# A change to a kernel

A Trainium2 kernel in raw Bass. Each change is traced through the code before it is run; then its result is given, and at the end why.

## The inputs

From the reference program:

~~~python
D_MODEL = 1024
BATCH = 1
SEQ = 256
DEPTH = 2
CHUNK = 64
EPS = 1e-6
HG_HEADS = 4
HG_DK = 128
HG_DV = 128
HG_WIDTH = HG_HEADS * HG_DV
SW_HEADS = 8
KV_HEADS = 2
GROUP = SW_HEADS // KV_HEADS
HEAD_DIM = 64
SW_WIDTH = SW_HEADS * HEAD_DIM
KV_WIDTH = KV_HEADS * HEAD_DIM
WINDOW = 128
W_CHUNKS = WINDOW // CHUNK
IN_WIDTH = 4 * HG_WIDTH + SW_WIDTH + 2 * KV_WIDTH + 2 * D_MODEL
D_FF = 3584
N_EXPERTS = 8
TOP_K = 2
N_DENSE = (DEPTH + 1) // 2
N_MOE = DEPTH // 2
PLE_DIM = 256
kernel_name = "hybrid_hgrn2_swa_moe_trunk"
_drawn_inputs = setup_inputs
def setup_inputs(seed: int = 0) -> dict:
    key = jax.random.key(seed)
    ks = jax.random.split(key, 24)
    f32 = jnp.float32
    def nrm(k, shape, fan_in):
        return jax.random.normal(k, shape, f32) * fan_in ** -0.5
    def gain(k, shape):
        return 1.0 + 0.02 * jax.random.normal(k, shape, f32)
    return {
        "x": jax.random.normal(ks[0], (BATCH, SEQ, D_MODEL), f32),
        "p": jax.random.normal(ks[1], (DEPTH, BATCH, SEQ, PLE_DIM), f32),
        "lb_logits": jax.random.normal(ks[2], (DEPTH, HG_WIDTH), f32),
        "g_mix": gain(ks[3], (DEPTH, D_MODEL)),
        "w_in": nrm(ks[4], (DEPTH, D_MODEL, IN_WIDTH), D_MODEL),
        "q_norm": gain(ks[5], (DEPTH, HEAD_DIM)),
        "k_norm": gain(ks[6], (DEPTH, HEAD_DIM)),
        "sinks": 0.5 * jax.random.normal(ks[7], (DEPTH, SW_HEADS), f32),
        "hgrn_norm": gain(ks[8], (DEPTH, HG_WIDTH)),
        "w_pa": nrm(ks[9], (DEPTH, HG_WIDTH, D_MODEL), HG_WIDTH),
        "w_pb": nrm(ks[10], (DEPTH, SW_WIDTH, D_MODEL), SW_WIDTH),
        "w_o": nrm(ks[11], (DEPTH, D_MODEL, D_MODEL), D_MODEL),
        "g_ffn": gain(ks[12], (DEPTH, D_MODEL)),
        "w_dense_gate": nrm(ks[13], (N_DENSE, D_MODEL, D_FF), D_MODEL),
        "w_dense_up": nrm(ks[14], (N_DENSE, D_MODEL, D_FF), D_MODEL),
        "w_dense_down": nrm(ks[15], (N_DENSE, D_FF, D_MODEL), D_FF),
        "w_router": nrm(ks[16], (N_MOE, D_MODEL, N_EXPERTS), D_MODEL),
        "w_moe_gate": nrm(ks[17], (N_MOE, N_EXPERTS, D_MODEL, D_FF), D_MODEL),
        "w_moe_up": nrm(ks[18], (N_MOE, N_EXPERTS, D_MODEL, D_FF), D_MODEL),
        "w_moe_down": nrm(ks[19], (N_MOE, N_EXPERTS, D_FF, D_MODEL), D_FF),
        "g_ple": gain(ks[20], (DEPTH, D_MODEL)),
        "w_ple_gate": nrm(ks[21], (DEPTH, D_MODEL, D_MODEL), D_MODEL),
        "w_ple_up": nrm(ks[22], (DEPTH, PLE_DIM, D_MODEL), PLE_DIM),
    }
def setup_inputs(seed=0):
    import zlib
    import numpy as np
    out = dict(_drawn_inputs(seed))
    spreads = {}
    factors = {'q_norm': 6.389, 'k_norm': 3.697, 'sinks': 8.0, 'g_ple': 8.0}
    for name, (base, spread) in spreads.items():
        noise = np.random.default_rng([zlib.crc32(name.encode()), seed]).standard_normal(out[name].shape)
        drawn = base * np.exp(spread * noise) if base else spread * noise
        out[name] = __import__('jax').numpy.asarray(drawn.astype(out[name].dtype))
    for name, factor in factors.items():
        out[name] = (out[name] * factor).astype(out[name].dtype)
    return out
~~~

## The kernel

This version passes the check below. Parts that the changes do not touch are left out, as marked.

~~~python
from contextlib import ExitStack
import concourse.bass as bass
from concourse import mybir
ALU = mybir.AluOpType
ACT = mybir.ActivationFunctionType
F32 = mybir.dt.float32
F32R = mybir.dt.float32r
I32 = mybir.dt.int32
U8 = mybir.dt.uint8
AX_X = mybir.AxisListType.X
P = 128
BANK = 512
EPS = 1e-6
CHUNK = 64
# ... lines 15 to 19 left out
TOP_K = 2
RAW_SLOTS = 6
# ... lines 22 to 25 left out
def build_trunk(nc, x_in, p_in, lb_logits, g_mix, w_in, q_norm, k_norm, sinks, hgrn_norm, w_pa, w_pb, w_o,
                g_ffn, w_dense_gate, w_dense_up, w_dense_down, w_router, w_moe_gate, w_moe_up, w_moe_down,
                g_ple, w_ple_gate, w_ple_up, out):
    _, SEQ, D = x_in.shape
# ... lines 30 to 33 left out
    EXPERTS = w_moe_gate.shape[1]
    TILES = SEQ // P
# ... lines 36 to 39 left out
    STEPS = D_FF // BANK
    EXTRA = 3
    ITEMS = EXPERTS + EXTRA + 1
# ... lines 43 to 47 left out
    F, Q, G, QA, KVA, I, GATES = range(7)
# ... lines 49 to 52 left out
    PER_STEP = 2 * KD * BANK // UNIT + BANK // P * D // UNIT
    G_UNITS = KD * BANK // UNIT
    D_UNITS = BANK // P * D // UNIT
    PER_ITEM = STEPS * PER_STEP
# ... lines 57 to 92 left out
    MOE = UP1 + 1
# ... lines 94 to 97 left out
    FIRST_PARTS = [(0, 0, 1), (0, 1, 1), (0, 2, 1), (0, 3, 1), (1, 0, 2), (1, 2, 2)]
# ... lines 99 to 107 left out
    def item_gate(s):
        return 0 if s == 0 else 2 * G_UNITS + (s - 1) * PER_STEP
# ... lines 110 to 113 left out
    with ExitStack() as ctx:
        def sb(name, shape, dt=F32):
            return ctx.enter_context(nc.sbuf_tensor(name, shape, dt))
        def sem(name):
            return ctx.enter_context(nc.semaphore(name))
# ... lines 119 to 126 left out
        arena = sb("arena", [P, 4096 + 3584 + 5120 + 1536 + 1280])
# ... lines 128 to 157 left out
        pick = qk_mem[:, 0:256].rearrange("p (t s) -> p t s", t=TILES)
# ... lines 159 to 162 left out
        column = sb("column", [P, P])
        LEVELS = [16, 8, 4, 2, 1]
        masks = sb("masks", [P, 1 + len(LEVELS), BLOCK], U8)
        int_a = toks[:, 0:P].bitcast(I32)
        int_b = toks[:, P:2 * P].bitcast(I32)
        sw_mask = sb("sw_mask", [P, 2 * P])
        before = sb("before", [P, EXPERTS, EXPERTS])
# ... lines 170 to 179 left out
        CHUNKS = [slice(c * CHUNK, (c + 1) * CHUNK) for c in range(P // CHUNK)]
        minus_half = sb("minus_half", [P, 32])
# ... lines 182 to 197 left out
        pair_a, pair_b = pairs_mem[:, 0], pairs_mem[:, 1]
        rank = sb("rank", [P, TILES, EXPERTS])
        chosen = sb("chosen", [P, TILES, EXPERTS])
        gate_w = sb("gate_w", [P, TILES, EXPERTS])
        top = sb("top", [P, TILES])
        place = sb("place", [P, TILES, EXPERTS])
# ... lines 204 to 212 stand in the diff
        sum_token = sb("sum_token", [P, 1], I32)
# ... lines 214 to 226 stand in the diff
        def last_act(a, part):
            return a[:, 2 * part:2 * part + 2, :].rearrange("p k (t c) -> p k t c", t=TILES)
        def last_act_ps(part):
# ... lines 230 to 234 left out
        first_filled = [sem(f"first{k}_filled") for k in range(UNIT // BANK - 1)]
# ... lines 236 to 246 left out
        vector_step = sem("vector_step")
# ... lines 248 to 256 left out
        gains_loaded = sem("gains_loaded")
        x_gained_ready = sem("x_gained_ready")
        counted = sem("counted")
# ... lines 260 to 265 stand in the diff
        slots_loaded = sem("slots_loaded")
        hT_high = sem("hT_high")
        hT_ready = sem("hT_ready")
# ... lines 269 to 321 left out
        routed = sem("routed")
        picks_ready = sem("picks_ready")
# ... lines 324 to 331 left out
        item_actT = sem("item_actT")
        item_y_done = sem("item_y_done")
# ... lines 334 to 340 stand in the diff
        p_transposed = sem("p_transposed")
        pT_high = sem("pT_high")
# ... lines 343 to 356 left out
        def _(sp):
            for t in range(TILES):
                sp.dma_start(x[:, t, :], x_in[0, t * P:(t + 1) * P, :]).then_inc(x_loaded[t], 16)
            def load_unit(n, source, items=0):
                if n >= RAW_SLOTS:
                    sp.wait_ge(low_ready, n - RAW_SLOTS + 1 + items * PER_ITEM)
                k = source.shape[1]
                dst = raw[:, n % RAW_SLOTS, :].rearrange("p (k n) -> p k n", k=k)
                sp.dma_start(dst, source).then_inc(raw_filled[n % RAW_SLOTS], 16)
# ... lines 366 to 370 left out
            sp.dma_start(sink_row[:, :, :], sinks.unsqueeze(0).to_broadcast([P, DEPTH, SW_HEADS])).then_inc(router_loaded, 16)
# ... lines 372 to 382 left out
            sp.wait_ge(routed, 1)
            count = sp.value_load(n_items_i[0:1, 0:1], min_val=EXPERTS, max_val=EXPERTS + EXTRA)
# ... lines 385 to 398 left out
        def _(pool):
            steps = [0]
            def link(ins):
                steps[0] += 1
                ins.then_inc(pool_step, 1)
                pool.wait_ge(pool_step, steps[0])
# ... lines 405 to 410 left out
            nc.gpsimd.iota(int_b, pattern=[[0, P]], base=0, channel_multiplier=1).then_inc(pool_constants, 1)
            def norm_rstd(n):
                pool.wait_ge(squares_ready, TILES * (n + 1))
                link(nc.gpsimd.tensor_scalar(meansq[:, :], sumsq[:, :], 1.0 / D, EPS, ALU.mult, ALU.add))
                nc.gpsimd.tensor_tensor(rstd[:, :], meansq[:, :], minus_half[:, 0:TILES], ALU.pow).then_inc(rstd_ready, 1)
# ... lines 416 to 419 left out
            def fetch_slots():
                pool.wait_ge(normed_ready, TILES)
                pool.dma_start(x_sum[0:SEQ, :].rearrange("(t p) d -> p t d", p=P), x[:, :, :]).then_inc(sums_stored, 16)
                pool.dma_start(x_sum[SEQ:SEQ + P, :], x[:, 0, :]).then_inc(sums_stored, 16)
                pool.dma_start(x_rows[0:SEQ, :].rearrange("(t p) d -> p t d", p=P), normed[:, :, :]).then_inc(rows_stored, 16)
                pool.dma_start(x_rows[SEQ:SEQ + P, :], normed[:, 0, :]).then_inc(rows_stored, 16)
# ... lines 426 to 456 stand in the diff
                    nc.gpsimd.memset(y_rows, 0.0).then_inc(item_y_ready, 2)
                norm_rstd(3 * layer + 1)
# ... lines 459 to 462 left out
        def _(act_e):
            split = [0]
            def keep_up(used, items=0, end=None):
                while split[0] < (used + SLOTS if end is None else min(used + SLOTS, end)):
                    n = split[0]
                    act_e.wait_ge(raw_filled[n % RAW_SLOTS], 16 * (n // RAW_SLOTS + 1) + items * (16 * PER_ITEM // RAW_SLOTS))
                    if n >= SLOTS:
                        act_e.wait_ge(units_used, n - SLOTS + 1 + items * PER_ITEM)
                    nc.scalar.activation(w_hi[:, n % SLOTS, :], raw[:, n % RAW_SLOTS, :], ACT.Copy).then_inc(high_ready, 1)
                    split[0] += 1
# ... lines 473 to 507 left out
            def mixer(layer):
                base = MIX_AT[layer]
                tasks = len(TASKS) * layer
                def take(c, dst, func, of_heads=False):
# ... lines 512 to 514 left out
                    for t in range(TILES):
# ... lines 516 to 518 left out
                        nc.scalar.activation(dst(t), src, func, scale=rstd[:, t:t + 1]).then_inc(proj_taken, 1)
# ... lines 520 to 625 left out
            def experts():
# ... lines 627 to 643 left out
                count = act_e.value_load(n_items_i[0:1, 0:1], min_val=EXPERTS, max_val=EXPERTS + EXTRA)
                with act_e.Fori(0, count) as t:
# ... lines 646 to 668 left out
                    for half in range(2):
# ... lines 670 to 672 left out
                        else:
                            act_e.wait_ge(units_used, t * PER_ITEM + MOE + PER_ITEM)
# ... lines 675 to 679 left out
            def embedding(layer, items=0):
# ... lines 681 to 693 left out
                else:
                    for piece, (t, half) in enumerate(PIECES):
                        if piece < 3:
                            act_e.wait_ge(out_pieces, 3 * PLE1_OUT + piece + 1)
                        else:
                            act_e.wait_ge(units_used, base + GATE_UNITS + items * PER_ITEM)
# ... lines 700 to 712 left out
            def first_high_part(part):
                n, k, count = FIRST_PARTS[part]
# ... lines 715 to 755 left out
        def _(dve):
            steps = [0]
            def link(ins):
                steps[0] += 1
                ins.then_inc(vector_step, 1)
                dve.wait_ge(vector_step, steps[0])
            split = [0]
            def keep_up(used, items=0, end=None):
                while split[0] < (used + SLOTS if end is None else min(used + SLOTS, end)):
                    n = split[0]
                    dve.wait_ge(high_ready, n + 1 + items * PER_ITEM)
                    nc.vector.tensor_tensor(w_lo[:, n % SLOTS, :], raw[:, n % RAW_SLOTS, :],
                                            w_hi[:, n % SLOTS, :].bitcast(F32), ALU.subtract).then_inc(low_ready, 1)
                    split[0] += 1
            def low(part, full, cols):
                return nc.vector.tensor_tensor(part[1][cols], full, part[0][cols].bitcast(F32), ALU.subtract)
            def first_constants():
                dve.wait_ge(pool_constants, 1)
                nc.vector.tensor_tensor(ident[:, :], int_a, int_b, ALU.is_equal).then_inc(vector_constants, 1)
                dve.wait_ge(params_transposed, 1)
                nc.vector.memset(sw_mask[:, :], 0.0)
                nc.vector.tensor_copy(params[:, 0:PARAM_ROWS], banks(TRB)[:, 0:PARAM_ROWS]).then_inc(params_ready, 1)
                dve.wait_ge(params_ready, 1)
            def bound_exponents():
# ... lines 780 to 783 left out
                nc.vector.tensor_tensor(lb_tmp[:, 2, :], l1, lb_tmp[:, 0, :], ALU.subtract).then_inc(lb_diffs, 1)
            def bounds():
# ... lines 786 to 788 left out
                link(nc.vector.tensor_tensor(lb_tmp[:, 4, :], lb_tmp[:, 1, :], lb_tmp[:, 3, :], ALU.mult))
                link(nc.vector.tensor_tensor(lb_tmp[:, 5, :], lb_tmp[:, 2, :], lb_tmp[:, 3, :], ALU.mult))
                link(nc.vector.tensor_tensor(lb_tmp[:, 5, :], lb_tmp[:, 4, :], lb_tmp[:, 5, :], ALU.add))
                nc.vector.tensor_tensor(lb[:, 0, :], lb_tmp[:, 4, :], lb_tmp[:, 4, :], ALU.subtract)
                link(nc.vector.tensor_tensor(lb[:, 1, :], lb_tmp[:, 5, :], lb_tmp[:, 4, :], ALU.subtract))
                link(nc.vector.tensor_scalar(lb_rest[:, :, :], lb[:, :, :], -1.0, 1.0, ALU.mult, ALU.add))
            def constants():
# ... lines 796 to 807 stand in the diff
                nc.vector.tensor_copy(column[:, :], int_a)
                link(nc.vector.tensor_tensor(later[:, :], int_a, int_b, ALU.is_gt))
                nc.vector.tensor_tensor(add_parts[:, :], ident[0:2 * EXPERTS, 0:EXPERTS], ident[0:2 * EXPERTS, EXPERTS:2 * EXPERTS], ALU.add)
                for own in BLOCKS:
                    nc.vector.tensor_copy(masks[own, 0, :], ident[own, own])
                link(nc.vector.tensor_tensor(int_a, int_a, int_b, ALU.bitwise_xor))
                for own in BLOCKS:
# ... lines 815 to 858 left out
            def weigh(layer, j):
# ... lines 860 to 863 left out
                nc.vector.tensor_tensor(ev[:, :, 1, :], ev[:, :, 1, :], qv[:, :, 1, :], ALU.mult).then_inc(level_ready, 1)
# ... lines 865 to 883 left out
            def head_means(heads, width, squares):
                link(nc.vector.reduce_sum(head_sumsq[:, 0:heads], squares, AX_X))
                nc.vector.tensor_scalar(head_meansq[:, 0:heads], head_sumsq[:, 0:heads], 1.0 / width, EPS,
                                        ALU.mult, ALU.add).then_inc(head_sums, 1)
# ... lines 888 to 898 left out
            def softmax_max(layer, a):
# ... lines 900 to 904 left out
                def own(values):
# ... lines 906 to 912 left out
                nc.vector.tensor_tensor(own(sw_sink), sink, own(sw_max), ALU.subtract).then_inc(sw_max_ready, 1)
            def attention_norm(layer, a):
# ... lines 915 to 921 left out
                nc.vector.tensor_tensor(of_task(qkv[:, t, 0:SW], a, HEAD_DIM),
# ... lines 923 to 925 left out
                                        ALU.mult).then_inc(yb_ready, 1)
            def mixer(layer):
# ... lines 928 to 969 left out
                nc.vector.tensor_scalar(qbT.rearrange("p (b h) t -> p b (h t)", b=2), ps[:, UP:TRB + 1:2, :],
                                        params[:, Q_GAIN + layer:Q_GAIN + layer + 1], HEAD_DIM ** -0.5,
                                        ALU.mult, ALU.mult).then_inc(qkT_ready, 1)
# ... lines 973 to 1020 left out
                def merged_low(g):
                    dve.wait_ge(mergedT_high, 4 * layer + g + 1)
                    low(hT, banks(g).rearrange("p (k t) -> p k t", k=2),
                        (slice(None), slice(2 * g, 2 * g + 2))).then_inc(mergedT_ready, 1)
                for piece, (t, half) in enumerate(PIECES):
# ... lines 1026 to 1033 left out
                    nc.vector.tensor_tensor(branch[:, t, a_cols], branch[:, t, a_cols], branch[:, t, b_cols],
                                            ALU.add).then_inc(merged_ready, 1)
# ... lines 1036 to 1042 left out
            def add_to_x(stage, bank, used, n, gain):
                for piece, (t, half) in enumerate(PIECES):
# ... lines 1045 to 1050 left out
                    nc.vector.tensor_tensor(xv, xv, banks(bank + 2 * t + half), ALU.add).then_inc(x_updated, 1)
            def gain_x(t):
                dve.wait_ge(gains_loaded, 16)
                dve.wait_ge(x_updated, 4 * WO1_OUT + 3 + t)
                nc.vector.tensor_tensor(x_gained[:, t, :], x[:, t, :], gain_rows, ALU.mult).then_inc(x_gained_ready, 1)
            def dense():
                dve.wait_ge(rstd_ready, 2)
                for s in range(STEPS):
                    keep_up(DENSE0 + item_up(s) + G_UNITS - 1)
                    dve.wait_ge(units_used, DENSE0 + item_up(s) + G_UNITS)
                    for t in range(TILES):
                        dve.wait_ge(silu_done, TILES * s + t + 1)
                        nc.vector.scalar_tensor_tensor(act[t], banks(6 + t), rstd[:, t:t + 1], act[t],
                                                       ALU.mult, ALU.mult).then_inc(act_ready, 1)
                    if s < STEPS - 1:
                        keep_up(DENSE0 + (item_down(s - 1) + D_UNITS - 1 if s else item_up(s) + G_UNITS))
                        for t in range(TILES):
                            dve.wait_ge(actT_high, TILES * s + t + 1)
                            low(innerT, banks(6 + t).rearrange("p (k t) -> p k t", k=4),
                                (slice(None), slice(None), slice(t * P, (t + 1) * P))).then_inc(actT_ready, 1)
                for part in range(2):
                    keep_up(DENSE0 + item_down(STEPS - 2) + part)
                    dve.wait_ge(actT_high, TILES * (STEPS - 1) + part + 1)
                    nc.vector.tensor_tensor(last_act(innerT[1], part), last_act_ps(part), last_act(innerT[0], part).bitcast(F32),
                                            ALU.subtract).then_inc(actT_ready, 1)
                keep_up(PLE0 - 2)
                add_to_x(DENSE_OUT, 0, PLE0, 2, PLE_GAIN)
            def route():
                e2 = [P, TILES, EXPERTS, EXPERTS]
                dve.wait_ge(logits_done, 1)
                nc.vector.tensor_copy(logit_parts, banks(GATE)[0:2 * EXPERTS, 0:SEQ]).then_inc(logits_copied, 1)
# ... lines 1082 to 1084 left out
                own = logits[:, :, :].unsqueeze(3).to_broadcast(e2)
                nc.vector.tensor_tensor(pair_a[:, :, :, :], other, own, ALU.is_gt)
                link(nc.vector.tensor_tensor(pair_b[:, :, :, :], other, own, ALU.is_equal))
                link(nc.vector.tensor_tensor(pair_b[:, :, :, :], pair_b[:, :, :, :],
                                             before[:, :, :].unsqueeze(1).to_broadcast(e2), ALU.mult))
                link(nc.vector.tensor_tensor(pair_a[:, :, :, :], pair_a[:, :, :, :], pair_b[:, :, :, :], ALU.add))
                link(nc.vector.reduce_sum(rank[:, :, :], pair_a[:, :, :, :], AX_X))
                nc.vector.tensor_scalar(chosen[:, :, :], rank[:, :, :], TOP_K - 0.5, None, ALU.is_lt).then_inc(chosen_ready, 1)
                gain_x(1)
                dve.wait_ge(places_done, 1)
# ... lines 1095 to 1109 stand in the diff
                link(nc.vector.tensor_tensor(gate_w[:, :, :], gate_w[:, :, :], chosen[:, :, :], ALU.mult))
                link(nc.vector.reduce_sum(top[:, :], gate_w[:, :, :], AX_X))
# ... lines 1112 to 1179 stand in the diff
                        keep_up(MOE + item_up(s) + G_UNITS - (s > 0), t)
                        dve.wait_ge(units_used, t * PER_ITEM + MOE + item_up(s) + G_UNITS)
# ... lines 1182 to 1201 stand in the diff
                        if s == STEPS - 1:
                            actT_low_part(s)
                        if s:
                            keep_up(MOE + item_down(s - 1) + D_UNITS - (s == STEPS - 1), t)
                    keep_up(MOE + PER_ITEM - D_UNITS, t)
                    dve.wait_ge(spread_ready, t + 1)
                    nc.vector.tensor_copy(slot_now[:, :], slot_next[:, :]).then_inc(slot_copied, 1)
                    for half in range(2):
                        dve.wait_ge(gatheredT_high, KD * (t + 1) + 4 * half + 4)
                        low(hT, banks(GATE + half).rearrange("p (k s) -> p k s", k=4),
# ... lines 1212 to 1217 stand in the diff
                        norm_low(5, PLE_GAIN + KD, range(0, 4))
                    dve.wait_ge(item_combined, piece + 1)
                    xv = x[:, tile, half * BANK:(half + 1) * BANK]
                    nc.vector.tensor_tensor(xv, xv, banks(2 * tile + half), ALU.add).then_inc(item_added, 1)
                split[0] -= PER_ITEM
                return count
            def split_p(layer):
                dve.wait_ge(pT_high, layer + 1)
                low(inner, banks(P_BANK[layer]), (slice(None), slice(0, PLE * TILES))).then_inc(pT_ready, 1)
            def embedding(layer, items=0):
# ... lines 1228 to 1237 left out
                for piece, (t, half) in enumerate(PIECES):
# ... lines 1239 to 1251 left out
                    nc.vector.tensor_tensor(x[:, t, cols], x[:, t, cols], ple_gate[:, t, cols], ALU.add).then_inc(x_updated, 1)
            def first_low_part(part):
                n, k, count = FIRST_PARTS[part]
# ... lines 1255 to 1259 left out
                nc.vector.tensor_tensor(w_lo[:, n, cols], raw[:, n, cols], w_hi[:, n, cols].bitcast(F32),
                                        ALU.subtract).then_inc(low_ready if (n, k) in FIRST_ENDS else first_low, 1)
# ... lines 1262 to 1288 left out
        def _(pe):
            def products(o, x_parts, x_cols, n, width, k, cols, first, last, items=0):
# ... lines 1291 to 1293 left out
                elif k == 0 or (n, k) in FIRST_ENDS:
                    pe.wait_ge(low_ready, n + 1 + items * PER_ITEM)
# ... lines 1296 to 1303 left out
            def mm(o, lhsT, rhs, start, stop):
                return nc.tensor.matmul(o, lhsT, rhs, start=start, stop=stop)
# ... lines 1306 to 1593 left out
            def route():
# ... lines 1595 to 1621 left out
                for own in CHUNKS:
                    last = mm(counts[own], ones[:, own], chosen[:, 1, :], False, True)
                last.then_inc(places_done, 1)
            def gather_first():
                pe.wait_ge(picks_ready, 1)
                for k in range(KD):
                    for t in range(TILES):
                        last = mm(banks(GATE, 2)[:, k * P:(k + 1) * P], normed[:, t, k * P:(k + 1) * P], pick[:, t, :],
# ... lines 1630 to 1640 stand in the diff
                   True, True).then_inc(item_combined, 1)
            def flip_summed_x(half):
                pe.wait_ge(item_added, 2 * half + 2)
                flip_half(x, NORM_BANK[2], half, x_transposed)
            def experts():
                route()
                ple_up_tile(1, [(0, 0), (0, 1)])
                pe.wait_ge(normed_ready, TILES)
# ... lines 1649 to 1655 stand in the diff
                    def step_product(first_unit, bank, first=False):
                        for k in range(KD):
                            if first and k % 4 == 0:
                                pe.wait_ge(gatheredT_ready, t * 2 + k // 4 + 1)
                            last = products(banks(bank), hT, columns(k, 0), MOE + first_unit + k // 4, BANK, k % 4,
                                            slice(0, BANK), k == 0, k == KD - 1, t)
# ... lines 1662 to 1672 left out
                    for s in range(STEPS):
                        if s:
                            pe.wait_ge(item_silu, t * STEPS + s)
                        step_product(item_gate(s), GATE, s == 0)
                        if s:
                            flip(s - 1)
# ... lines 1679 to 1687 stand in the diff
                                for half in range(2):
                                    last = down_tile(s - 1, k, half)
                                if k % 2:
# ... lines 1691 to 1710 left out
                pe.wait_ge(spread_ready, count)
                for piece, (t, half) in enumerate(PIECES):
                    pe.wait_ge(item_y_ready, count * 2 + 1 + half)
                    if piece == 3:
                        pe.wait_ge(gatheredT_ready, count * 2 + 2)
# ... lines 1716 to 1744 left out
            count = experts()
# ... lines 1746 to 1765 left out
~~~

## The check

Each version is built for the chip and then run in the instruction-level simulator with its race detector on. The run must end, and the outputs must be finite and agree with the reference within bounds. A version can fail by a data race, a semaphore race, a deadlock, NaN or inf, wrong values, a read of memory that it has not written, or a refusal by the build. The simulator fills memory that was never written with NaN and refuses most reads of bytes that still belong to an earlier tile.

## Change 1, to the kernel above

~~~diff
--- before.py
+++ after.py
@@ -204,9 +204,13 @@
         over = sb("over", [P, EXPERTS])
         over_before = sb("over_before", [P, EXPERTS])
         extra_of = sb("extra_of", [P, EXTRA, EXPERTS])
-        item_place = sb("item_place", [P, TILES, ITEMS])
-        slot_columns = sb("slot_columns", [P, TILES, 1 + ITEMS])
-        item_gate_w = slot_columns[:, :, 0:ITEMS]
+        slot_columns = sb("slot_columns", [P, TILES, 2])
+        slots = sb("slots", [P, ITEMS, 2])
+        entries = sb("entries", [P, TILES, TOP_K, 2])
+        codes = sb("codes", [P, TILES, TOP_K], I32)
+        code_max = sb("code_max", [P, TILES])
+        code_sum = sb("code_sum", [P, TILES])
+        code_base, code_over, code, first_code, first_gate = (pair_b[:, :, n, :] for n in range(5))
         slot_now = sb("slot_now", [P, 3])
         slot_next = sb("slot_next", [P, 3])
         slot_token = sb("slot_token", [P, 1], I32)
@@ -214,13 +218,14 @@
         pad_row = sb("pad_row", [P, 1])
         pad_now = sb("pad_now", [P, 1])
         pool_spare = sb("pool_spare", [P, 1])
-        item_expert = sb("item_expert", [P, ITEMS])
+        extra_expert = sb("extra_expert", [P, EXTRA])
         item_expert_i = sb("item_expert_i", [P, ITEMS], I32)
         n_items = sb("n_items", [P, 1])
         n_items_i = sb("n_items_i", [P, 1], I32)
         ps = ctx.enter_context(nc.psum_tensor("ps", [P, 8, BANK], F32))
         x_rows = nc.dram_tensor("x_rows", [SEQ + P, D], F32)
         x_sum = nc.dram_tensor("x_sum", [SEQ + P, D], F32)
+        slot_rows = nc.dram_tensor("slot_rows", [P * ITEMS, 2], F32)
         GATE, UP, TRA, TRB = 4, 5, 6, 7
         def banks(b, n=1):
             return ps[:, b:b + n, :].rearrange("p b n -> p (b n)")
@@ -260,6 +265,11 @@
         gates_ready = sem("gates_ready")
         rows_stored = sem("rows_stored")
         slots_done = sem("slots_done")
+        pads_written = sem("pads_written")
+        codes_ready = sem("codes_ready")
+        entries_ready = sem("entries_ready")
+        slot_rows_stored = sem("slot_rows_stored")
+        slot_rows_loaded = sem("slot_rows_loaded")
         tokens_ready = sem("tokens_ready")
         spare_written = sem("spare_written")
         slot_copied = sem("slot_copied")
@@ -334,7 +344,6 @@
         item_y_ready = sem("item_y_ready")
         sums_stored = sem("sums_stored")
         sum_token_ready = sem("sum_token_ready")
-        pads_ready = sem("pads_ready")
         x_summed = sem("x_summed")
         item_combined = sem("item_combined")
         item_added = sem("item_added")
@@ -426,31 +435,49 @@
                 pool.wait_ge(rows_stored, 32)
                 pool.wait_ge(sums_stored, 32)
                 nc.gpsimd.memset(pool_spare[:, :], 0.0).then_inc(spare_written, 1)
+                pool.wait_ge(codes_ready, 1)
+                pool.wait_ge(entries_ready, 1)
+                pool.wait_ge(slot_rows_stored, 16)
+                for t in range(TILES):
+                    for n in range(TOP_K):
+                        pool.wait_ge(spare_written, TOP_K * t + n + 1)
+                        nc.gpsimd.tensor_tensor(pool_spare[:, :], minus_half[:, 0:1], minus_half[:, 0:1],
+                                                ALU.add).then_inc(spare_written, 1)
+                        nc.gpsimd.indirect_dma_start(out=slot_rows[:, :], out_offset=bass.IndirectOffsetOnAxis(codes[:, t, n:n + 1], 0),
+                                                     in_=entries[:, t, n, :], in_offset=None).then_inc(slot_rows_stored, 16)
+                pool.wait_ge(slot_rows_stored, 16 + 16 * TILES * TOP_K)
+                pool.wait_ge(spare_written, TILES * TOP_K + 1)
+                nc.gpsimd.tensor_tensor(pool_spare[:, :], minus_half[:, 0:1], minus_half[:, 0:1], ALU.add).then_inc(spare_written, 1)
+                pool.dma_start(slots[:, :, :], slot_rows[:, :].rearrange("(s i) c -> s i c", i=ITEMS)).then_inc(slot_rows_loaded, 16)
+                spares = TILES * TOP_K + 2
                 pool.wait_ge(routed, 1)
                 count = pool.value_load(n_items_i[0:1, 0:1], min_val=EXPERTS, max_val=EXPERTS + EXTRA)
                 with pool.Fori(0, count) as t:
                     pool.wait_ge(item_y_ready, t * 2 + 2)
                     pool.wait_ge(sums_stored, t * 16 + 32)
                     pool.wait_ge(sum_token_ready, t + 1)
-                    pool.wait_ge(spare_written, t * 2 + 1)
+                    pool.wait_ge(spare_written, t * 2 + spares)
                     nc.gpsimd.tensor_tensor(pool_spare[:, :], minus_half[:, 0:1], minus_half[:, 0:1],
                                             ALU.add).then_inc(spare_written, 1)
                     nc.gpsimd.indirect_dma_start(out=x_sum[:, :], out_offset=bass.IndirectOffsetOnAxis(sum_token[:, 0:1], 0),
                                                  in_=y_rows, in_offset=None, compute_op=ALU.add).then_inc(sums_stored, 16)
                     pool.wait_ge(tokens_ready, t + 1)
-                    pool.wait_ge(spare_written, t * 2 + 2)
+                    pool.wait_ge(spare_written, t * 2 + spares + 1)
                     nc.gpsimd.tensor_tensor(pool_spare[:, :], minus_half[:, 0:1], minus_half[:, 0:1],
                                             ALU.add).then_inc(spare_written, 1)
                     nc.gpsimd.indirect_dma_start(out=x_slots, out_offset=None, in_=x_rows[:, :],
                                                  in_offset=bass.IndirectOffsetOnAxis(slot_token[:, 0:1], 0)).then_inc(slots_loaded, 16)
                 pool.wait_ge(sums_stored, count * 16 + 32)
-                pool.wait_ge(spare_written, count * 2 + 1)
+                pool.wait_ge(spare_written, count * 2 + spares)
                 nc.gpsimd.tensor_tensor(pool_spare[:, :], minus_half[:, 0:1], minus_half[:, 0:1], ALU.add).then_inc(spare_written, 1)
                 pool.dma_start(x[:, :, :], x_sum[0:SEQ, :].rearrange("(t p) d -> p t d", p=P)).then_inc(x_summed, 16)
             for layer in range(DEPTH):
                 norm_rstd(3 * layer)
                 heads_rstd(2 * layer, TILES * (SW_HEADS + KV_HEADS))
                 heads_rstd(2 * layer + 1, TILES * HEADS)
+                if layer == 0:
+                    pool.wait_ge(pads_written, 1)
+                    pool.dma_start(slot_rows[:, :].rearrange("(s i) c -> s i c", i=ITEMS), slots[:, :, :]).then_inc(slot_rows_stored, 16)
                 if layer:
                     pool.wait_ge(merged_transposed, 4 * DEPTH)
                     pool.dma_start(gain_rows, g_ffn[layer:layer + 1, :].to_broadcast([P, D])).then_inc(gains_loaded, 16)
@@ -796,12 +823,16 @@
                 keep_up(MIX0 + 1)
                 dve.wait_ge(router_high, 1)
                 nc.vector.tensor_tensor(router_parts[:, :, 1, :], router[:, :, :], router_parts[:, :, 0, :].bitcast(F32), ALU.subtract)
-                link(nc.vector.tensor_copy(slot_columns[:, 0, ITEMS:ITEMS + 1], int_b[:, 0:1]))
-                link(nc.vector.tensor_scalar(slot_columns[:, 0, ITEMS:ITEMS + 1], slot_columns[:, 0, ITEMS:ITEMS + 1], -float(SEQ), None, ALU.add))
-                nc.vector.tensor_scalar(slot_columns[:, 1, ITEMS:ITEMS + 1], slot_columns[:, 0, ITEMS:ITEMS + 1], float(P), None, ALU.add)
-                nc.vector.tensor_scalar(sum_token[:, :], slot_columns[:, 0, ITEMS:ITEMS + 1], 2.0 * SEQ, None,
-                                        ALU.add).then_inc(sum_token_ready, 1)
-                nc.vector.tensor_scalar(pad_row[:, :], slot_columns[:, 0, ITEMS:ITEMS + 1], float(SEQ), None, ALU.add)
+                link(nc.vector.tensor_copy(pad_row[:, :], int_b[:, 0:1]))
+                for t in range(TILES):
+                    nc.vector.tensor_scalar(slot_columns[:, t, 1:2], pad_row[:, :], float(t * P - SEQ), None, ALU.add)
+                    nc.vector.tensor_scalar(entries[:, t, :, 0], pad_row[:, :].to_broadcast([P, TOP_K]), float(t * P), None, ALU.add)
+                nc.vector.tensor_scalar(sum_token[:, :], pad_row[:, :], float(SEQ), None, ALU.add).then_inc(sum_token_ready, 1)
+                nc.vector.memset(slots[:, :, 1], 0.0)
+                nc.vector.tensor_scalar(slots[:, :, 0], pad_row[:, :].to_broadcast([P, ITEMS]), float(SEQ), None,
+                                        ALU.add).then_inc(pads_written, 1)
+                nc.vector.tensor_scalar(item_expert_i[:, 0:EXPERTS], int_a[:, 0:EXPERTS], 0, None, ALU.add)
+                nc.vector.memset(item_expert_i[:, EXPERTS:ITEMS], 0)
                 nc.vector.memset(sw_mask[0:CHUNK, 0:CHUNK], MASKED)
                 nc.vector.memset(sw_mask[0:CHUNK, 3 * CHUNK:4 * CHUNK], MASKED)
                 nc.vector.memset(sw_mask[CHUNK:P, 0:2 * CHUNK], MASKED)
@@ -1095,15 +1126,15 @@
                 place_ps = banks(TRA)[:, 0:TILES * EXPERTS].rearrange("p (t e) -> p t e", t=TILES)
                 count_ps = banks(TRA)[:, TILES * EXPERTS:(TILES + 1) * EXPERTS]
                 link(nc.vector.scalar_tensor_tensor(place[:, :, :], place_ps, 1.0, chosen[:, :, :], ALU.add, ALU.mult))
-                link(nc.vector.tensor_scalar(item_place[:, :, 0:EXPERTS], place[:, :, :], -1.0, None, ALU.add))
-                make_picks(slice(0, 1))
+                for t in range(TILES):
+                    last = nc.vector.tensor_scalar(pick[:, t, :], column[:, :], 1.0, place[:, t, 0:1], ALU.add, ALU.is_equal)
+                last.then_inc(picks_ready, 1)
                 link(nc.vector.reduce_max(top[:, :], logits[:, :, :], AX_X))
                 nc.vector.tensor_tensor(gate_w[:, :, :], logits[:, :, :], top[:, :].unsqueeze(2).to_broadcast([P, TILES, EXPERTS]),
                                         ALU.subtract).then_inc(top_ready, 1)
                 link(nc.vector.tensor_scalar(over[:, :], count_ps, P + 0.5, None, ALU.is_gt))
                 link(nc.vector.reduce_sum(n_items[:, :], over[:, :], AX_X))
                 nc.vector.tensor_scalar(n_items_i[:, :], n_items[:, :], float(EXPERTS), None, ALU.add).then_inc(counted, 1)
-                extra_places()
                 dve.wait_ge(counted, 1)
                 count = dve.value_load(n_items_i[0:1, 0:1], min_val=EXPERTS, max_val=EXPERTS + EXTRA)
                 dve.wait_ge(route_exps, TILES)
@@ -1112,68 +1143,75 @@
                 link(nc.vector.reciprocal(top[:, :], top[:, :]))
                 link(nc.vector.tensor_tensor(gate_w[:, :, :], gate_w[:, :, :],
                                              top[:, :].unsqueeze(2).to_broadcast([P, TILES, EXPERTS]), ALU.mult))
-                nc.vector.tensor_copy(item_gate_w[:, :, 0:EXPERTS], gate_w[:, :, :]).then_inc(gates_ready, 1)
-                extra_gates()
+                nc.vector.tensor_copy(slot_columns[:, :, 0:1], gate_w[:, :, 0:1]).then_inc(gates_ready, 1)
                 return count
-            def extra_places():
+            def place_codes():
+                tokens = [P, TILES, EXPERTS]
                 pa1 = pair_a[:, 0, :, :]
                 link(nc.vector.tensor_tensor(pa1, over[:, :].unsqueeze(1).to_broadcast([P, EXPERTS, EXPERTS]), before[:, :, :], ALU.mult))
                 link(nc.vector.reduce_sum(over_before[:, :], pa1, AX_X))
+                shift = pair_a[:, 1, 0, :]
+                link(nc.vector.scalar_tensor_tensor(code_base, column[:, 0:EXPERTS].unsqueeze(1).to_broadcast(tokens), 1.0 - ITEMS,
+                                                    chosen[:, :, :], ALU.add, ALU.mult))
+                nc.vector.scalar_tensor_tensor(code, place[:, :, :], float(ITEMS), code_base, ALU.mult, ALU.add)
+                link(nc.vector.scalar_tensor_tensor(shift, column[:, 0:EXPERTS], float(ITEMS * P - EXPERTS), over_before[:, :],
+                                                    ALU.add, ALU.subtract))
+                link(nc.vector.scalar_tensor_tensor(code_over, place[:, :, :], P + 0.5, shift.unsqueeze(1).to_broadcast(tokens),
+                                                    ALU.is_gt, ALU.mult))
+                link(nc.vector.tensor_tensor(code, code, code_over, ALU.subtract))
+                nc.vector.reduce_sum(code_sum[:, :], code, AX_X)
+                link(nc.vector.reduce_max(code_max[:, :], code, AX_X))
+                link(nc.vector.tensor_tensor(first_code, code, code_max[:, :].unsqueeze(2).to_broadcast(tokens), ALU.is_equal))
+                nc.vector.tensor_scalar(codes[:, :, 0], code_max[:, :], -1.0, None, ALU.add)
+                nc.vector.scalar_tensor_tensor(codes[:, :, 1], code_sum[:, :], -1.0, code_max[:, :], ALU.add,
+                                               ALU.subtract).then_inc(codes_ready, 1)
+            def place_gates():
+                link(nc.vector.tensor_tensor(first_gate, gate_w[:, :, :], first_code, ALU.mult))
+                nc.vector.reduce_sum(entries[:, :, 0, 1], first_gate, AX_X)
+                link(nc.vector.tensor_tensor(first_code, gate_w[:, :, :], first_gate, ALU.subtract))
+                nc.vector.reduce_sum(entries[:, :, 1, 1], first_code, AX_X).then_inc(entries_ready, 1)
+            def extras():
+                link(nc.vector.tensor_tensor(over[:, :], over[:, :], column[:, 0:EXPERTS], ALU.mult))
                 for r in range(EXTRA):
                     last = nc.vector.scalar_tensor_tensor(extra_of[:, r, :], over_before[:, :], float(r), over[:, :],
                                                           ALU.is_equal, ALU.mult)
                 link(last)
-                nc.vector.tensor_tensor(pair_a[:, :, 0:EXTRA, :], place[:, :, :].unsqueeze(2).to_broadcast([P, TILES, EXTRA, EXPERTS]),
-                                        extra_of[:, :, :].unsqueeze(1).to_broadcast([P, TILES, EXTRA, EXPERTS]), ALU.mult)
-            def extra_gates():
-                pairs = [P, TILES, EXTRA, EXPERTS]
-                extra = extra_of[:, :, :].unsqueeze(1).to_broadcast(pairs)
-                link(nc.vector.tensor_tensor(pair_b[:, :, 0:EXTRA, :], gate_w[:, :, :].unsqueeze(2).to_broadcast(pairs), extra, ALU.mult))
-            def extras():
-                nc.vector.memset(item_place[:, :, ITEMS - 1:ITEMS], -1.0)
-                link(nc.vector.reduce_sum(item_place[:, :, EXPERTS:ITEMS - 1], pair_a[:, :, 0:EXTRA, :], AX_X))
-                dve.wait_ge(slots_done, 1)
-                nc.vector.memset(item_gate_w[:, :, ITEMS - 1:ITEMS], 0.0)
-                nc.vector.reduce_sum(item_gate_w[:, :, EXPERTS:ITEMS - 1], pair_b[:, :, 0:EXTRA, :], AX_X)
-                nc.vector.tensor_scalar(item_place[:, :, EXPERTS:ITEMS - 1], item_place[:, :, EXPERTS:ITEMS - 1],
-                                        -1.0 - P, None, ALU.add)
-                nc.vector.memset(item_expert[:, :], 0.0)
-                link(nc.vector.tensor_tensor(pair_a[:, 0, 0:EXTRA, :], extra_of[:, :, :],
-                                             column[:, 0:EXPERTS].unsqueeze(1).to_broadcast([P, EXTRA, EXPERTS]), ALU.mult))
-                nc.vector.tensor_copy(item_expert[:, 0:EXPERTS], column[:, 0:EXPERTS])
-                link(nc.vector.reduce_sum(item_expert[:, EXPERTS:ITEMS - 1], pair_a[:, 0, 0:EXTRA, :], AX_X))
-                nc.vector.tensor_copy(item_expert_i[:, :], item_expert[:, :]).then_inc(routed, 1)
-                dve.wait_ge(routed, 1)
-            def make_picks(item):
-                for t in range(TILES):
-                    last = nc.vector.tensor_scalar(pick[:, t, :], column[:, :], item_place[:, t, item], None, ALU.is_equal)
-                last.then_inc(picks_ready, 1)
-            def take_slots(dst, item):
-                table = banks(TRB)
-                nc.vector.tensor_copy(dst[:, 0:1], table[:, item])
-                nc.vector.tensor_scalar(dst[:, 1:2], table[:, ITEMS:ITEMS + 1], float(SEQ), None, ALU.add)
-                return nc.vector.tensor_scalar(dst[:, 2:3], table[:, ITEMS:ITEMS + 1], float(SEQ - P), None, ALU.add)
+                link(nc.vector.reduce_sum(extra_expert[:, :], extra_of[:, :, :], AX_X))
+                nc.vector.tensor_copy(item_expert_i[:, EXPERTS:ITEMS - 1], extra_expert[:, :]).then_inc(routed, 1)
             def gathered_low(half):
                 dve.wait_ge(gatheredT_high, 4 * half + 4)
                 low(hT, banks(GATE + half).rearrange("p (k s) -> p k s", k=4),
                     (slice(None), slice(4 * half, 4 * half + 4), slice(0, P))).then_inc(gatheredT_ready, 1)
+            def first_slots():
+                dve.wait_ge(slots_done, 1)
+                table = banks(TRB)[:, 1:2]
+                nc.vector.tensor_copy(slot_now[:, 0:1], banks(TRB)[:, 0:1])
+                nc.vector.tensor_scalar(slot_now[:, 1:2], table, float(SEQ), None, ALU.add)
+                nc.vector.tensor_scalar(slot_now[:, 2:3], table, float(SEQ - P), None, ALU.add)
+                link(nc.vector.tensor_scalar(pad_now[:, :], table, 0.0, pad_row[:, 0:1], ALU.is_equal, ALU.mult))
+                link(nc.vector.scalar_tensor_tensor(slot_token[:, :], table, float(SEQ), pad_now[:, :], ALU.add, ALU.add))
             def experts():
                 count = route()
                 gathered_low(0)
                 keep_up(UP1)
                 gathered_low(1)
-                extras()
-                table = banks(TRB)[:, ITEMS:ITEMS + 1]
-                link(nc.vector.tensor_scalar(pad_now[:, :], table, 0.0, pad_row[:, 0:1], ALU.is_equal, ALU.mult))
-                nc.vector.scalar_tensor_tensor(slot_token[:, :], table, float(SEQ), pad_now[:, :], ALU.add, ALU.add)
-                link(take_slots(slot_now, slice(0, 1)))
                 keep_up(MOE - 1)
-                with dve.Fori(0, count) as t:
+                def item(t, first=False):
                     def actT_low_part(s):
                         dve.wait_ge(item_actT_high, t * STEPS + s + 1)
                         low(innerT, banks(TRA).rearrange("p (k t) -> p k t", k=4),
                             (slice(None), slice(None), slice(s % 2 * P, (s % 2 + 1) * P))).then_inc(item_actT, 1)
                     for s in range(STEPS):
+                        if first and s == 0:
+                            keep_up(MOE, t)
+                            first_slots()
+                        if first and s == 1:
+                            keep_up(MOE + item_gate(s), t)
+                            place_codes()
+                            keep_up(MOE + item_gate(s) + 1, t)
+                            place_gates()
+                            keep_up(MOE + item_gate(s) + 2, t)
+                            extras()
                         keep_up(MOE + item_gate(s) + G_UNITS, t)
                         if s:
                             actT_low_part(s - 1)
@@ -1182,20 +1220,17 @@
                         dve.wait_ge(item_silu, t * STEPS + s + 1)
                         nc.vector.scalar_tensor_tensor(act[s % 2], act[s % 2], slot_now[:, 0:1], banks(UP),
                                                        ALU.mult, ALU.mult).then_inc(item_act, 1)
-                        if s == 0:
-                            make_picks(bass.ds(t + 1, 1))
-                        if s == 2:
-                            dve.wait_ge(slots_done, t + 2)
+                        if s == 3:
+                            dve.wait_ge(slot_rows_loaded, 16)
                             dve.wait_ge(sums_stored, t * 16 + 48)
                             nc.vector.tensor_copy(sum_token[:, :], slot_token[:, :]).then_inc(sum_token_ready, 1)
-                            nc.vector.tensor_scalar(pad_now[:, :], banks(TRB)[:, ITEMS:ITEMS + 1], 0.0, pad_row[:, 0:1],
-                                                    ALU.is_equal, ALU.mult).then_inc(pads_ready, 1)
                             dve.wait_ge(sum_token_ready, t + 2)
-                            dve.wait_ge(pads_ready, t + 1)
-                            nc.vector.scalar_tensor_tensor(slot_token[:, :], banks(TRB)[:, ITEMS:ITEMS + 1], float(SEQ),
-                                                           pad_now[:, :], ALU.add, ALU.add).then_inc(tokens_ready, 1)
-                            take_slots(slot_next, bass.ds(t + 1, 1))
-                        if s == 3:
+                            token = slots[:, bass.ds(t + 1, 1), 0]
+                            nc.vector.tensor_copy(slot_token[:, :], token).then_inc(tokens_ready, 1)
+                            nc.vector.tensor_copy(slot_next[:, 0:1], slots[:, bass.ds(t + 1, 1), 1])
+                            nc.vector.tensor_copy(slot_next[:, 1:2], token)
+                            nc.vector.tensor_scalar(slot_next[:, 2:3], token, -float(P), None, ALU.add)
+                        if s == 4:
                             nc.vector.tensor_scalar(spread[:, 0:P], column[:, :], slot_now[:, 1:2], None, ALU.is_equal)
                             nc.vector.tensor_scalar(spread[:, P:2 * P], column[:, :], slot_now[:, 2:3], None,
                                                     ALU.is_equal).then_inc(spread_ready, 1)
@@ -1212,6 +1247,10 @@
                             (slice(None), slice(4 * half, 4 * half + 4), slice(0, P))).then_inc(gatheredT_ready, 1)
                     keep_up(MOE + PER_ITEM - 1, t)
                     dve.wait_ge(slot_copied, t + 1)
+                item(0, True)
+                split[0] -= PER_ITEM
+                with dve.Fori(1, count) as t:
+                    item(t)
                 dve.wait_ge(x_summed, 16)
                 for piece, (tile, half) in enumerate(PIECES):
                     if piece == 3:
@@ -1630,11 +1669,10 @@
                                   t == 0, t == TILES - 1)
                     if k % 4 == 3:
                         last.then_inc(gathered, 1)
-            def slot_table(columns_of):
+            def slot_table():
                 for n in range(TILES):
-                    for slots in CHUNKS:
-                        last = mm(banks(TRB)[slots, columns_of], pick[:, n, slots], slot_columns[:, n, columns_of],
-                                  n == 0, n == TILES - 1)
+                    for own in CHUNKS:
+                        last = mm(banks(TRB)[own, 0:2], pick[:, n, own], slot_columns[:, n, :], n == 0, n == TILES - 1)
                 last.then_inc(slots_done, 1)
             def spread_piece(t, half):
                 mm(banks(2 * t + half), spread[:, t * P:(t + 1) * P], y_rows[:, half * BANK:(half + 1) * BANK],
@@ -1649,7 +1687,7 @@
                 gather_first()
                 ple_up_tile(1, [(1, 0), (1, 1)])
                 pe.wait_ge(gates_ready, 1)
-                slot_table(slice(0, 1 + ITEMS, ITEMS))
+                slot_table()
                 pe.wait_ge(counted, 1)
                 count = pe.value_load(n_items_i[0:1, 0:1], min_val=EXPERTS, max_val=EXPERTS + EXTRA)
                 with pe.Fori(0, count) as t:
@@ -1679,9 +1717,7 @@
                         step_product(item_up(s), UP)
                         if s == 1:
                             pe.wait_ge(item_y_ready, t * 2 + 2)
-                            pe.wait_ge(picks_ready, t + 2)
                             pe.wait_ge(ple_up_taken, TILES)
-                            slot_table(slice(0, 1 + ITEMS))
                         if s:
                             pe.wait_ge(item_actT, t * STEPS + s)
                             for k in range(4):
~~~

### Trace

1. Hunks, in order.
 - Buffers: `item_place` and `item_expert` go. `slot_columns` shrinks to [P,2,2]. `slots` [P,12,2], `entries` [P,2,2,2], `codes` [P,2,2] I32, `code_max`, `code_sum` and `extra_expert` are new, with five views of `pair_b`.
 - DRAM `slot_rows` [1536,2] is new.
 - Semaphores: five are added and `pads_ready` goes.
 - Pool: four scatters into `slot_rows`, one reload, shifted `spare_written` counts, and a layer 0 pad store.
 - Vector constants: `pad_row`, `entries`, `slots` and `item_expert_i`.
 - `route`: picks for expert 0 only.
 - New: `place_codes`, `place_gates`, `first_slots`; `extras` is rewritten.
 - Vector item loop: item 0 is peeled; next-slot work moves to s=3 and spread to s=4.
 - PE: one two-column slot table in TRB, and no table in the loop.

2. Sizes. ITEMS = 8+3+1 = 12. Unit indices use `k // 4`, so UNIT = 2048, G_UNITS = 2, D_UNITS = 2, PER_STEP = 6, STEPS = 7 and PER_ITEM = 42. s=4 therefore exists. `slots` adds 96 bytes per partition and the other new buffers are tiny, while `item_place` and `item_expert` go, so space closes.

3. Does the code name the right row? `place` is the 1-based position times `chosen`. `code_base` = (e+1-12)·chosen and `code` = 12·place + base = 12(place-1)+e+1.
 - First slot of expert 0: 1, row 0. Place 128 of expert 7: 1532, row 1531.
 - Place 129 of expert e: `code_over` = e+1536-8-over_before. The result is 9+over_before, row 8+r, which is slot 0 of item 8+r.
 - An unchosen entry has place 0, base 0, over 0, hence code 0.
 - The two chosen codes are distinct and positive, so max gives one and sum minus max gives the other. Both have 1 subtracted.
 - All are integers far below 2^24. Rows stay under 1536.

4. Ordering inside `place_codes`. `code` is not linked, but `shift` after it is, and the Trainium skill's ScalarE and TensorE pages give the Vector queue as strict FIFO. The link on the later instruction closes the read of `code`. `reduce_sum` into `code_sum` precedes the linked `reduce_max` likewise. `shift` is `pair_a[:, 1, 0, :]`, disjoint from `pa1`. All of `code`'s elements are written before the reductions. The unseen definition of `pairs_mem` leaves open whether it shares bytes with a buffer live in item 0.

5. Gates. `first_code` is one-hot at the larger code. `first_gate` and its sum go to `entries[:, :, 0, 1]`; gate minus first goes to the second. That matches `codes` 0 and 1. `first_code` is overwritten after its reader is linked. `entries_ready` sits on the last writer, and the token halves were written in `constants` on the same engine.

6. Pads and tokens. `pad_row` = p. `slots[:, :, 0]` = p+256 and gate 0, then `pads_written`. The layer 0 DMA fills every row of `slot_rows`, so no unwritten row is reloaded. For a pad, `slot_next[1]` ≥ 256 and `slot_next[2]` ≥ 128 match no column. A real token gives token and token-128, as spread needs. Initial `sum_token` = p+256, as before.

7. Pool counts. The memset gives `spare_written` 1. Four trips wait 1, 2, 3, 4 and end at 5. The reload waits 5 and makes 6, which is `spares`. Item t waits 2t+6 and 2t+7; the tail waits 2·count+6. `slot_rows_stored`: 16 before the scatters, then the full 16+64 = 80 before the reload. An intermediate value is never relied on while several are in flight. Do the four scatters race? Every (token, choice) has its own row, so their bytes are disjoint and no order is needed. A detector treating a scatter as the whole tensor would object; nothing printed says it does.

8. First item's slots. `pick` = (column+1 == place[:,t,0]); place 0 and places above 128 match nothing. PE waits `gates_ready`, and the table has gate and token-256 in TRB columns 0 and 1. n=0 starts each 64-partition half and n=1 accumulates, on separate quadrants. `first_slots` waits `slots_done`, and its final links cover all `slot_now` writes before the first activation product. The reading of TRB now comes inside item 0; printed flips there use TRA, products use GATE and UP, and down uses the low banks. No printed writer of TRB follows in the item loop.

9. Peeling and `split`. Before item 0 it is MOE-1+SLOTS; after it, MOE+41+SLOTS; minus 42 restores the start. The loop over 1..count-1 is traced from the same state, and the printed subtraction after it remains. `link` appears only in the `first` branch, outside the dynamic loop, so its fixed counts stay valid.

10. Can `routed`, now in item 0 at s=1, deadlock? Vector first needs `keep_up(MOE+6)`, which needs `high_ready` up to unit MOE+5+SLOTS. PE reaches use of gate(1) after `item_silu` 1 and low units, with no need of `routed`. Flip(0) needs `item_act` 1, issued before. SP waits `routed` after left-out lines; whether they load that far is not printed. The passing order already had `keep_up(UP1)` before `extras()`, needing units to MOE+SLOTS-2, so part of item 0 loads before `routed`. A head carried round the loop would load surplus units after the last item and upset `raw_filled`, so loading item 0 whole beforehand is the natural form. Scalar's wait before its count is also unseen; `counted` exists for that use. This remains the main risk.

11. s=3 at t=0: waits `slot_rows_loaded` 16 and `sums_stored` 48. Pool reaches its first scatter into `x_sum` after codes, entries and `routed`, all from s=1, and `item_y_ready` 2 comes from the memset. No cycle. `sum_token_ready` becomes 2 and is waited before `slot_token` is overwritten. At t=7 the waits are 160 and 9. The last item with count=11 reads index 11, inside 12 and always a pad. The `slot_next` writes precede `spread_ready` at s=4, which is waited before the copy to `slot_now`; `slot_copied` protects the next trip.

12. `extras`: `over` is multiplied by column after `pa1` and the count have consumed it. Expert 0 contributes 0 correctly and unused extras give 0. `item_expert_i` 0..7 comes from `int_a` before the XOR, and its last entry is 0. `routed` sits on the final writer. The removed wait on `routed` guarded no later printed Vector read.

13. Weighing. Arithmetic, counts and visible hazards close. The riskiest new access is the reload of `slots` from the scattered `slot_rows`, closed by `pool.wait_ge(slot_rows_stored, 16 + 16 * TILES * TOP_K)` and by the Vector wait on `slot_rows_loaded`. What remains is a deadlock through unseen loads before `routed`, then an unseen alias of `pairs_mem`. The forecast is a pass.

Verdict before the run: it passes the check (chance of passing: 77 in 100).

### Result

The version passed the check.

## Why change 1 passed

A near version failed with a data race:

~~~text
RaceCondition: Single-core race (core 0)
READ(arena) without proper synchronization with prior op WRITE(arena) which is DVE instruction #531, but this READ is only synchronized with DVE instructions through #530.
Prior Instruction I-2873 : DVE TensorTensor wait:S[vector_step]>=101 out=[dt.float32@arena_set+12952:[[15616, 128], [64, 2], [1, 8]]] in=[dt.float32@arena_set+12944:[[15616, 128], [64, 2], [1, 8]], dt.float32@code_max_set:[[2, 128], [1, 2], [0, 8]]] op=AluOpType.is_equal 
[cut]
~~~

From that version to this one:

~~~diff
--- before.py
+++ after.py
@@ -1162,5 +1162,5 @@
                 nc.vector.reduce_sum(code_sum[:, :], code, AX_X)
                 link(nc.vector.reduce_max(code_max[:, :], code, AX_X))
-                nc.vector.tensor_tensor(first_code, code, code_max[:, :].unsqueeze(2).to_broadcast(tokens), ALU.is_equal)
+                link(nc.vector.tensor_tensor(first_code, code, code_max[:, :].unsqueeze(2).to_broadcast(tokens), ALU.is_equal))
                 nc.vector.tensor_scalar(codes[:, :, 0], code_max[:, :], -1.0, None, ALU.add)
                 nc.vector.scalar_tensor_tensor(codes[:, :, 1], code_sum[:, :], -1.0, code_max[:, :], ALU.add,
~~~

The easiest place to break is `first_code`. `place_codes` writes it, and `place_gates` reads it in `nc.vector.tensor_tensor(first_gate, gate_w[:, :, :], first_code, ALU.mult)`. The two `codes` writes between them have no Vector wait: `codes_ready` is awaited by Pool only. The `keep_up` between the helpers waits on `high_ready`, Scalar's count, which does not cover the write of `first_code`. What keeps it right is `link(nc.vector.tensor_tensor(first_code, code, ...))`, since `link` increments `vector_step` and waits for the new count.

The near version lacks only that `link`. Its message names the is_equal I-2873, output at arena+12952, input `code` at arena+12944. That is the 8-element distance between `pair_b` rows 3 and 2. The read is synchronized only through DVE #530, while the write is #531. The reader is cut off; it is likely the `first_gate` product.

The rule comes from the message: a Vector read needs a wait covering the Vector write, or an explicit drain, even on one queue. The Trainium skill's VectorE page agrees that the DRAIN does not make a same-engine read after write safe. It adds that one intervening DVE op removed the stale read in its measurement, and here three stand between: the two `codes` writes and the subtraction that the `keep_up` between the helpers issues for one more unit. Whether the near version would read stale bytes on a chip is not run.

Unlinked writes such as `code` are covered by a `link` on a later Vector instruction.

The trace in hindsight. The forecast was right. Steps 4 and 5 carried the closest reasoning, but neither tested the wait between the write of `first_code` and its first read. Step 5 covered only its later overwrite, so the line that the near version lacks was never named. Recounting finds one false statement: step 4 cites the ScalarE page for the Vector queue being strict FIFO, and that page does not say it. The TensorE page does, so the argument of step 4 stands. Step 8 on the flips and down products, and step 10 on the loads before `routed`, rested on left-out lines. Step 4 left the extent of `pairs_mem` open. The pass settles, for the simulator, the alias doubt of step 4, the scatter doubt of step 7 and the deadlock doubt of step 10.

To carry over. When a change splits a Vector computation into helpers called apart, check each value passed from one to the next for a same-engine wait issued after its write. A semaphore that only another engine awaits does not by itself supply it, nor does a `keep_up` wait on Scalar's count where that count does not cover the write.
